# A change to a kernel

A Trainium2 kernel in raw Bass. Each change is traced through the code before it is run; then its result is given, and at the end why.

## The inputs

From the reference program:

~~~python
D_MODEL = 1024
BATCH = 1
SEQ = 1024
DEPTH = 1
D_MIX = D_MODEL
SB_HEAD_DIM = 64
D_SB = D_MIX // 2
SB_HEADS = D_SB // SB_HEAD_DIM
BLOCK_Q = 128
D_LRU = D_MIX // 4
LRU_BLOCKS = 4
LRU_BLOCK = D_LRU // LRU_BLOCKS
LRU_CONV_WIDTH = 4
LRU_C = 8.0
D_CONF = D_MIX // 4
CONF_CONV_WIDTH = 31
D_IN = 3 * D_SB + 2 * D_LRU + 2 * D_CONF
N_GROUPS = 4
EXPERTS_PER_GROUP = 8
N_EXPERTS = N_GROUPS * EXPERTS_PER_GROUP
TOP_K_FINE = 2
D_EXPERT = D_MODEL // 2
MOE_BLOCK = 256
EPS = 1e-6
DEPTH_2 = 2
GRID_W = 64
CTX_LEN = 256
DEEPNORM_ALPHA = (2 * DEPTH_2) ** 0.25
DEEPNORM_BETA = (8 * DEPTH_2) ** -0.25
LN_EPS = 1e-6
N_EVEN = (DEPTH_2 + 1) // 2
N_ODD = DEPTH_2 // 2
GLA_HEADS = 4
GLA_DK = 64
GLA_DV = 128
GLA_QK_W = GLA_HEADS * GLA_DK
GLA_V_W = GLA_HEADS * GLA_DV
GLA_GATE_RANK = 16
GLA_TAU = 16.0
GLA_CHUNK = 64
MLA_HEADS = 8
MLA_NOPE = 64
MLA_ROPE = 32
MLA_V = 64
MLA_Q_RANK = 256
MLA_KV_RANK = 128
MLA_V_W = MLA_HEADS * MLA_V
MLA_SCALE = (MLA_NOPE + MLA_ROPE) ** -0.5
def setup_inputs(seed=0):
    out = dict(first_inputs(seed))
    for name, value in second_inputs(seed + 1).items():
        if name != "x":
            out[name + "_2"] = value
    return out
def setup_inputs(seed=0):
    import zlib
    import numpy as np
    out = dict(_drawn_inputs(seed))
    spreads = {}
    factors = {'k_norm_g': 2.785,
     'lru_ba': 8.0,
     'lru_bx': 6.201,
     'conf_ln_b': 4.255,
     'conf_pw_b': 2.903,
     'ctx_2': 8.0,
     'c_ctx_2': 4.153,
     'ada_b_2': 5.148,
     'gla_b_2': 8.0,
     'gla_norm_g_2': 8.0,
     'mla_q_norm_g_2': 8.0,
     'mla_w_uq_2': 6.905,
     'mla_kv_norm_g_2': 8.0,
     'sgu_b_2': 4.841}
    for name, (base, spread) in spreads.items():
        noise = np.random.default_rng([zlib.crc32(name.encode()), seed]).standard_normal(out[name].shape)
        drawn = base * np.exp(spread * noise) if base else spread * noise
        out[name] = jnp.asarray(drawn.astype(out[name].dtype))
    for name, factor in factors.items():
        out[name] = (out[name] * factor).astype(out[name].dtype)
    return out
~~~

## The kernel

This version passes the check below. Parts that the changes do not touch are left out, as marked.

~~~python
from contextlib import ExitStack
import concourse.bass as bass
from concourse import mybir
F32 = mybir.dt.float32
F32R = mybir.dt.float32r
I32 = mybir.dt.int32
U32 = mybir.dt.uint32
ALU = mybir.AluOpType
ACT = mybir.ActivationFunctionType
AX = mybir.AxisListType.X
ADD, SUB, MUL, MAX, MIN = ALU.add, ALU.subtract, ALU.mult, ALU.max, ALU.min
EPS = 1e-6
# ... lines 13 to 15 left out
        self.sem, self.step, self.n, self.count = sem, step, 0, {}
    def up(self, *key):
        self.n += self.step
        assert not Signal.settled or self.count[key] == self.n, (self.sem, key)
        self.count[key] = self.n
        return self.sem, self.step
    def at(self, *key):
        return self.sem, self.count[key] if Signal.settled else self.count.get(key, 0)
# ... lines 24 to 26 left out
    def up(self, *key):
        return self.base.up(self.stage, *key)
    def at(self, *key):
        return self.base.at(self.stage, *key)
# ... lines 31 to 42 left out
    def wait_ge(self, sem, value):
        if value > self.had.get(id(sem), 0):
            self.had[id(sem)] = value
            self.e.wait_ge(sem, value)
    def then(self, ins, sig, *key):
        ins.then_inc(*sig.up(*key))
        self.wait_ge(*sig.at(*key))
class Ring:
    def __init__(self, banks):
        self.banks, self.bank, self.before, self.empty = banks, {}, {}, {}
        self.start()
    def start(self):
        self.at, self.held = {}, {}
    def take(self, key, order):
        n = self.at.get(order, 0)
        self.at[order] = n + 1
# ... lines 59 to 61 left out
        self.before[key] = self.held.get(b)
        self.held[b] = key
        return self.banks[b]
    def ps(self, *key):
        return self.banks[self.bank[key]]
    def emptied(self, *key):
        return self.empty.get(self.before[key], [])
    def frees(self, key, *counts):
        self.empty[key] = list(counts)
# ... lines 71 to 73 left out
T = 1024
NT = 8
D = 1024
CAP = 128
NEXP = 32
NOV = 15
NBLK = NEXP + NOV
K4 = 256
DFT_SCALE = float((T * 128.0) ** -0.5)
def constants():
# ... lines 84 to 87 left out
    parts = {
        "ident": s == t, "ones": s + t >= 0, "bd64": same, "sltu": s < t, "glaf": same & (s <= t), "glar": same & (s >= t),
    }
    ang = np.arange(128) * 2.0 * np.pi / 128
    c2 = np.arange(128)[:, None] * np.arange(128)[None, :] % 128
    parts["perm"] = (s // 32 == t // 32) & (s % 32 == (t + 16) % 32)
# ... lines 94 to 100 stand in the diff
    n = np.arange(T)
    a = np.concatenate([(n // 64).astype(np.float32)[:, None] * inv, (n % 64).astype(np.float32)[:, None] * inv], 1)
    a = a.astype(np.float32)
    cos, sin = np.cos(a).T, np.sin(a).T
    rope_c = np.tile(np.concatenate([cos, cos]), (4, 1))
# ... lines 106 to 112 left out
    return {
        "k_small": np.ascontiguousarray(np.concatenate(flat, 1)),
        "k_rope": np.stack([rope_c, rope_s]).astype(np.float32),
        "k_dft": cn.astype(np.float32),
    }
def build(nc, A, out):
# ... lines 119 to 125 stand in the diff
    NC = at
    ctx = ExitStack()
    with ctx:
# ... lines 129 to 135 stand in the diff
        sigs = []
        def sig(name, step=1):
            sigs.append(Signal(ctx.enter_context(nc.semaphore(name)), step))
            return sigs[-1]
        def load(name):
            return sig(name, 16)
        def mem(kb, shape, p=128):
            n = 1
            for s in shape:
                n *= s
            o = round(kb * K4)
            ap = MEM[0:p, o:o + n]
            if len(shape) == 2:
                ap = ap.rearrange("p (a b) -> p a b", a=shape[0])
            if len(shape) == 3:
                ap = ap.rearrange("p (a b c) -> p a b c", a=shape[0], b=shape[1])
            return ap
        rounds = {}
        def rounded(kb, n):
# ... lines 155 to 158 left out
        def cst(name):
            o, n = constants_at[name]
            return CS[:, o:o + n]
        small_at = [0]
# ... lines 163 to 169 stand in the diff
        def mm3(p, o, l, r, c, ls, rs, first, last):
            mm(p, o, l.hi[c][:, ls], r.hi[c][:, rs], first, False)
# ... lines 172 to 194 left out
        X = mem(0, [NT, D])
# ... lines 196 to 198 left out
        class Pieces:
            def __init__(self, name, pieces, loads):
# ... lines 201 to 203 left out
                slot = {}
# ... lines 205 to 209 left out
            def rows(self, kb, srcs, R, n):
# ... lines 211 to 231 left out
            def frees(self, i, count):
                self.free[i] = count
# ... lines 234 to 253 left out
        def piece(kb, src, col, n=256):
# ... lines 255 to 259 left out
        def proj3(p, key, w, col, src, t0, m=128, n=512):
# ... lines 261 to 275 left out
        class Turned:
# ... lines 277 to 337 left out
            def split_scalar(self, p):
                for q, c, m in self.blocks():
                    s_ = slice(512 * q, 512 * q + 128 * m)
# ... lines 341 to 356 left out
            def split_vector(self, p):
                p.wait_ge(*self.dve.at("norm", self.n // 2 * 2 - 1))
                for q, c, m in self.blocks():
                    s_ = slice(512 * q, 512 * q + 128 * m)
# ... lines 361 to 374 left out
        rows = mem(150, [256])
# ... lines 376 to 418 left out
            p.e.tensor_copy(ct, PB.ps("rows")[:, 0:94]).then_inc(*pro_dve.up("ct"))
# ... lines 420 to 448 left out
        in_pe, in_act, in_dve = sig("in_pe"), sig("in_act"), sig("in_dve")
# ... lines 450 to 694 left out
        AZ = (7,)
        def conf_tensor(p):
            for _ in range(62):
                yield
            for half in range(2):
                s0 = slice(512 * half, 512 * half + 512)
                cb = take(p, "cm", half, order=AZ)
# ... lines 702 to 707 left out
                cb = take(p, "cs", half, order=AZ)
# ... lines 709 to 715 left out
                for j in range(2):
                    cb = take(p, "cw", half, j, order=AZ)
# ... lines 718 to 792 left out
        def conf_pool(p):
            p.wait_ge(*pro_pe.at("rows"))
# ... lines 795 to 798 left out
        DV, DVD = mem(96, [NT, 512]), mem(TB, [NT, 512])
        STEP = rounded(162, 384)
        ITEMS = [(hp, qt) for hp in range(4) for qt in range(8)]
        N_AT = len(ITEMS)
        CHUNK = [(s, c) for s, (hp, qt) in enumerate(ITEMS) for c in range(1 + qt // 4)]
# ... lines 804 to 812 stand in the diff
        WL = [rounded(kb, 1024) for kb in (80, 84, 88, 92, 96, 100, 160, 164)]
# ... lines 814 to 823 stand in the diff
            p.wait_ge(*at_pe.at("t", N_AT - 1, 3))
            for i in range(NT):
                if i == 6:
                    p.wait_ge(*wo_dve.at(5))
                p.e.dma_start(X[:, i, :], xs[:, i, :]).then_inc(*x_in[i].up("again"))
        def steps_tensor(p):
            p.wait_ge(*at_act.at("step"))
# ... lines 831 to 856 left out
        def keys_tensor(p, s):
            hp, qt = ITEMS[s]
# ... lines 859 to 869 left out
        def turn_left_tensor(p, s):
            hp, qt = ITEMS[s]
# ... lines 872 to 881 left out
        def weighted_tensor(p, s):
            hp, qt = ITEMS[s]
# ... lines 884 to 890 left out
            for kb in range(2 * g + 2):
                parts = [(DV, 0, 256)] if kb < 2 * g else [(DVD, 0, 128), (DV, 128, 128)] if kb == 2 * g else [(DVD, 128, 128)]
# ... lines 893 to 898 left out
        def turn_left_copy(p, s):
            hp, qt = ITEMS[s]
# ... lines 901 to 934 left out
        def keep_scalar(p, s):
            hp, qt = ITEMS[s]
# ... lines 937 to 973 left out
        def left_vector(p, s):
            hp, qt = ITEMS[s]
            n = 128 * qt + 128
            p.wait_ge(*at_act.at("keep", CHUNK.index((s, qt // 4))))
            p.wait_ge(*at_pool.at("keep", s))
            for h in range(2):
                keep = KP[s % 3][:, h, 0:n][:, ::-1]
                p.e.tensor_tensor_scan(keep, keep, zero.broadcast_to([128, n]), 1.0, MUL, ADD).then_inc(*at_dve.up("left", s, h))
        def weighted_vector(p, s):
# ... lines 983 to 996 stand in the diff
                p.wait_ge(*at_act.at("keep", CHUNK.index((s, qt // 4))))
                p.e.affine_select(out=v, in_=v, compare_op=ALU.is_gt, fill=1.0, base=0, pattern=[[0, 2], [-1, 128]], channel_multiplier=1
                                  ).then_inc(*at_pool.up("keep", s))
# ... lines 1000 to 1067 left out
        def w_out_vector(p):
# ... lines 1069 to 1071 left out
            for i in range(NT):
                p.wait_ge(*x_in[i].at("again"))
                for q in range(2):
                    s_ = slice(512 * q, 512 * q + 512)
                    p.wait_ge(*wo_pe.at(i, q))
                    p.e.tensor_tensor(X[:, i, s_], PB.ps("wo", i, q), X[:, i, s_], ADD).then_inc(*wo_dve.up("x", i, q))
# ... lines 1078 to 1081 left out
                bn_row(p, n2_dve, i, X[:, i, :])
        ada_d = nc.dram_tensor("ada_d", [2, 2, 3072], F32).ap()
# ... lines 1084 to 1090 stand in the diff
        ada_pe, ada_act, ada_pool_ = sig("ada_pe"), sig("ada_act"), sig("ada_pool")
        def ada_pool(p):
# ... lines 1093 to 1102 left out
        def ada_fetch(p, i):
            g, k = i // 4, i % 4
            if i >= 5:
                p.wait_ge(*ada_pe.at(i - 5))
            if i == 5:
                p.wait_ge(*n2_pe.at("t", 0, 7))
                p.wait_ge(*h2_out.at(3))
# ... lines 1110 to 1127 left out
        def ada_tensor(p, i0, i1):
            for i in range(i0, i1):
                g, k = i // 4, i % 4
                ps = take_bank(p, 5 + g, "ada", g) if k == 0 else PB.ps("ada", g)
                if k == 0:
                    p.wait_ge(*ada_act.at("silu"))
                    p.wait_ge(*bias_in.at())
                    for j in range(4):
                        n = 4 * g + j
                        mm(p, ps[32 * j:32 * j + 32, :], cst("ident")[0:12, n:n + 1].broadcast_to([12, 32]), BIA, True, False)
                p.wait_ge(*ada_landed(i))
                for h in range(2):
                    for j in range(4):
                        last = mm(p, ps[32 * j:32 * j + 32, :], SCP[:, 2 * k + h, :], mem(ADA_AT[i][h], [2048])[:, 512 * j:512 * j + 512],
                                  False, k == 3 and h == 1)
                last.then_inc(*ada_pe.up(i))
        def ada_rows(p, g):
            p.wait_ge(*ada_pe.at(4 * g + 3))
            p.then(p.e.activation(ARW[g], PB.ps("ada", g), ACT.Copy), ada_act, "rows", g)
            PB.frees(("ada", g), ada_act.at("rows", g))
# ... lines 1148 to 1158 stand in the diff
        FEW = (0, 1, 2, 3, 4)
        wr_in, g2_in, h2_out, h2_rest_out = load("wr_in"), load("g2_in"), load("h2_out"), load("h2_rest_out")
        n2_pe, n2_act, n2_dve = sig("n2_pe"), sig("n2_act"), sig("n2_dve")
        def norm2_sync(p):
            p.wait_ge(*wo_pe.at(7, 1))
            p.e.dma_start(WR[:, :, 0:4], A["router_coarse"][0].rearrange("(p c) g -> p c g", c=8)).then_inc(*wr_in.up("c"))
# ... lines 1165 to 1172 stand in the diff
            p.wait_ge(*n2_act.at("rs"))
            p.wait_ge(*g2_in.at())
            for q in range(2):
                for j in range(4):
                    i = 4 * q + j
                    if i == 6:
                        p.wait_ge(*ada_pe.at(1))
                    p.e.scalar_tensor_tensor(H2[i], X[:, i, :], rs8[:, i:i + 1], G2R, MUL, MUL).then_inc(*n2_dve.up("h", i))
                for c in range(1, 8, 2):
                    p.wait_ge(*n2_pe.at("t", q, c))
                    p.e.tensor_copy(H2T[:, c, 512 * q:512 * q + 512], PB.ps("h2", q, c)).then_inc(*n2_dve.up("t", q, c))
                    PB.frees(("h2", q, c), n2_dve.at("t", q, c))
# ... lines 1185 to 1192 stand in the diff
                for j in range(4):
                    i = 4 * q + j
                    p.wait_ge(*n2_dve.at("h", i))
                    p.e.dma_start(h2d[128 * i:128 * i + 128, :], H2[i]).then_inc(*(h2_rest_out if q else h2_out).up(i))
                for c in range(0, 8, 2):
                    p.wait_ge(*n2_pe.at("t", q, c))
                    p.e.activation(H2T[:, c, 512 * q:512 * q + 512], PB.ps("h2", q, c), ACT.Copy).then_inc(*n2_act.up("t", q, c))
                    PB.frees(("h2", q, c), n2_act.at("t", q, c))
            p.wait_ge(*n2_pe.at("logits"))
# ... lines 1202 to 1204 left out
        def norm2_tensor(p):
            ada_tensor(p, 0, 2)
            for q in range(2):
                for c in range(8):
                    ps = take(p, "h2", q, c, order=FEW)
                    for j in range(4):
                        p.wait_ge(*n2_dve.at("h", 4 * q + j))
                        last = p.e.transpose(ps[:, 128 * j:128 * j + 128], H2[4 * q + j][:, c::8], cst("ident"))
                    last.then_inc(*n2_pe.up("t", q, c))
# ... lines 1214 to 1216 left out
            for c in range(8):
                for q in range(2):
                    p.wait_ge(*(n2_dve if c % 2 else n2_act).at("t", q, c))
                    last = mm(p, ps[64 * q:64 * q + 36, :], WR[:, c, :], H2T[:, c, 512 * q:512 * q + 512], c == 0, c == 7)
            last.then_inc(*n2_pe.up("logits"))
            p.wait_ge(*n2_act.at("logits"))
            for i in range(NT):
                q0 = 64 * (i // 4)
                ps = PB.ps("tokens", i // 4) if i % 4 else take(p, "tokens", i // 4, order=FEW)
# ... lines 1226 to 1232 stand in the diff
            for s in shape:
                n *= s
            ap = mem(rt_at[0], list(shape))
            rt_at[0] += n / 256
            return ap
        rt_pe, rt_act, rt_dve = sig("rt_pe"), sig("rt_act"), sig("rt_dve")
# ... lines 1239 to 1243 left out
        mc, ec, oc, sc, wg_ = tmp(8), tmp(8, 4), tmp(8, 4), tmp(8), tmp(8)
        mask, pen, LM = tmp(8, 32), tmp(8, 32), tmp(8, 32)
        m1, m2, o1, o2 = tmp(8), tmp(8), tmp(8, 32), tmp(8, 32)
        G1, G2 = small(8), small(8)
        e2, s2 = tmp(8), tmp(8)
# ... lines 1249 to 1269 stand in the diff
            for q in range(2):
                last = e.tensor_copy(L[:, 4 * q:4 * q + 4, :], PB.ps("tokens", q)[:, 0:144].rearrange("p (a b) -> p a b", a=4))
# ... lines 1272 to 1275 left out
            e.tensor_tensor(ec, LC, bcast(mc, 4), SUB).then_inc(*rt_dve.up("ec"))
            p.wait_ge(*rt_act.at("ec"))
# ... lines 1278 to 1302 left out
            p.wait_ge(*rt_pe.at("tot"))
# ... lines 1304 to 1312 left out
            p.then(e.tensor_tensor(BO, BO, cst("eidx"), SUB), rt_dve, "bo")
            p.wait_ge(*rt_pe.at("pos"))
# ... lines 1315 to 1317 left out
            p.then(e.tensor_tensor(OV, OV, BO.unsqueeze(1).broadcast_to([128, 8, 32]), MUL), rt_dve, "moved")
            p.then(e.tensor_tensor(PO, PO, OV, ADD), rt_dve, "slot")
            p.then(e.tensor_tensor(PO, PO, cst("eidx").unsqueeze(1).broadcast_to([128, 8, 32]), ADD), rt_dve, "place")
# ... lines 1321 to 1343 stand in the diff
            p.wait_ge(*rt_dve.at("d2"))
            p.e.activation(e2, e2, ACT.Exp).then_inc(*rt_act.up("e2"))
            for g in range(3):
                ada_rows(p, g)
        def router_tensor(p):
# ... lines 1349 to 1352 left out
            mm(p, ps[:, 0:256], cst("ones"), PR.rearrange("p a b -> p (a b)"), False, True).then_inc(*rt_pe.up("pos"))
            ps = take(p, "tot", order=FEW)
            p.wait_ge(*rt_dve.at("tot"))
# ... lines 1356 to 1374 stand in the diff
        for e in range(NEXP):
            turns += [(e, UW), (e + 1, GW), (e, DW)]
        pieces, place = [], {}
        for e, (nm, c, n) in turns:
            if e < NEXP:
                for q in range(2):
                    r = slice(c // 2 * q, c // 2 * q + c // 2)
                    place[nm, e, q] = len(pieces)
# ... lines 1383 to 1389 stand in the diff
        HTB = [mem(56, [4, 128]), mem(58, [4, 128])]
        YBE = [mem(60, [1024]), mem(192, [1024])]
        XH = [[rounded(o + 2 * q, 512) for q in range(4)] for o in (40, 176)]
# ... lines 1393 to 1403 stand in the diff
        def gather(p, n):
# ... lines 1405 to 1424 stand in the diff
            for e in range(NEXP):
                product_tensor(p, e, 1, (lambda: turn_tensor(p, e + 1)) if e + 1 < NEXP else None)
                if e + 1 < NEXP:
# ... lines 1428 to 1431 left out
        def turn_tensor(p, n):
            k = n % 2
            p.wait_ge(*rows_in[k].at(n))
            for q in range(2):
# ... lines 1436 to 1438 left out
                last.then_inc(*moe_pe.up("x", n, q))
        def product_tensor(p, n, v, middle):
            hi, lo = cols(XH[n % 2][0:2], 4), cols(XH[n % 2][2:4], 4)
            for q in range(2):
                i = place[("exp_w_gate", "exp_w_up")[v], n, q]
                if q == 0:
                    ps = take_bank(p, 2 + v, "gu", n, v)
                    p.wait_ge(*moe_dve.at("x", n, 1))
# ... lines 1447 to 1503 left out
        def product_scalar(p, n, v, middle):
# ... lines 1505 to 1508 left out
            if v == 0:
                p.wait_ge(*moe_pe.at("gu", n, 0, 1))
                if n >= 2:
                    p.wait_ge(*moe_dve.at("hd", n - 2))
                p.e.activation(SGB[n % 2], PB.ps("gu", n, 0), ACT.Silu).then_inc(*moe_act.up("silu", n))
                PB.frees(("gu", n, 0), moe_act.at("silu", n))
        def turn_hidden_scalar(p, n):
            p.wait_ge(*moe_pe.at("h", n))
            if n >= 2:
                p.wait_ge(*moe_pe.at("y", n - 2, 1, 1))
            p.e.activation(HH[n % 2][0], PB.ps("h", n), ACT.Copy).then_inc(*moe_act.up("h", n))
        def down_scalar(p, n):
            k = n % 2
            if n >= 2:
                p.wait_ge(*y_out[k].at(n - 2))
            for o in range(2):
# ... lines 1525 to 1532 stand in the diff
            product_vector(p, 0, 0, None)
            for e in range(NEXP):
                product_vector(p, e, 1, (lambda: turn_vector(p, e + 1)) if e + 1 < NEXP else None)
                if e + 1 < NEXP:
# ... lines 1537 to 1541 left out
        def turn_vector(p, n):
            for q in range(2):
                l = XH[n % 2][2 + q]
                p.wait_ge(*moe_act.at("x", n, q))
                if n >= 2:
                    p.wait_ge(*moe_pe.at("gu", n - 2, 1, 1))
                p.e.tensor_tensor(l, PB.ps("x", n, q), XH[n % 2][q].bitcast(F32), SUB).then_inc(*moe_dve.up("x", n, q))
                PB.frees(("x", n, q), moe_dve.at("x", n, q))
        def product_vector(p, n, v, middle):
# ... lines 1551 to 1554 left out
            if v == 1:
                p.wait_ge(*moe_pe.at("gu", n, 1, 1))
                p.wait_ge(*moe_act.at("silu", n))
                if n >= 2:
                    p.wait_ge(*moe_pe.at("h", n - 2))
                p.e.tensor_tensor(HDB[n % 2], PB.ps("gu", n, 1), SGB[n % 2], MUL).then_inc(*moe_dve.up("hd", n))
                PB.frees(("gu", n, 1), moe_dve.at("hd", n))
        def turn_hidden_vector(p, n):
            h, l = HH[n % 2]
            p.wait_ge(*moe_act.at("h", n))
            if n >= 2:
                p.wait_ge(*moe_pe.at("y", n - 2, 1, 1))
            p.e.tensor_tensor(l, PB.ps("h", n), h.bitcast(F32), SUB).then_inc(*moe_dve.up("h", n))
            PB.frees(("h", n), moe_dve.at("h", n))
        ov_pe, ov_act, ov_dve = sig("ov_pe"), sig("ov_act"), sig("ov_dve")
        ov_rows = [load("ov_rows0_in"), load("ov_rows1_in")]
        ov_w = [load("ov_gate_in"), load("ov_up_in"), load("ov_down_in")]
        ov_y = [load("ov_y0_out"), load("ov_y1_out")]
        past = sig("past_overflow")
        OVW = [mem(96, [8, 512]), mem(64, [8, 512]), mem(80, [4, 1024])]
        def overflow(p, name, body):
            p.wait_ge(*rt_dve.at("ei"))
            p.wait_ge(*moe_pe.at("y", NEXP - 1, 1, 1))
# ... lines 1578 to 1584 stand in the diff
                p.wait_ge(*ov_pe.at("y", NOV - 1, 1))
                for k in range(2):
                    p.wait_ge(*ov_y[k].at(NOV - 1 - (NOV - 1 - k) % 2))
# ... lines 1588 to 1599 left out
        def overflow_pool(p):
            for b in range(NOV):
                k = b % 2
# ... lines 1603 to 1610 stand in the diff
                p.wait_ge(*ov_rows[k].at(b))
                for q in range(2):
                    if b:
                        p.wait_ge(*ov_dve.at("x", b - 1, q))
# ... lines 1615 to 1617 left out
                for v in range(2):
                    p.wait_ge(*ov_w[v].at(b))
                    p.wait_ge(*ov_dve.at("x", b, 1))
                    if b:
                        p.wait_ge(*(ov_dve.at("hd", b - 1) if v else ov_act.at("silu", b - 1)))
# ... lines 1623 to 1625 left out
                p.wait_ge(*ov_dve.at("hd", b))
                if b:
                    p.wait_ge(*ov_act.at("h", b - 1))
# ... lines 1629 to 1632 left out
                p.wait_ge(*ov_act.at("h", b))
                for q in range(2):
                    if b:
                        p.wait_ge(*(ov_act if q else ov_dve).at("y", b - 1))
# ... lines 1637 to 1639 left out
        def overflow_scalar(p):
            for b in range(NOV):
                k = b % 2
                p.wait_ge(*ov_pe.at("gu", b, 0))
                if b >= 2:
                    p.wait_ge(*ov_dve.at("hd", b - 2))
                p.e.activation(SGB[k], banks[2], ACT.Silu).then_inc(*ov_act.up("silu", b))
# ... lines 1647 to 1649 left out
                p.e.activation(HTB[k], banks[4].rearrange("p (a b) -> p a b", a=4), ACT.Copy).then_inc(*ov_act.up("h", b))
                p.wait_ge(*ov_pe.at("y", b, 1))
# ... lines 1652 to 1660 stand in the diff
                for q in range(2):
                    p.wait_ge(*ov_pe.at("x", b, q))
                    if b >= 2:
                        p.wait_ge(*ov_pe.at("gu", b - 2, 1))
                    p.e.tensor_copy(XTB[k][:, 4 * q:4 * q + 4, :], banks[q].rearrange("p (a b) -> p a b", a=4)
                                    ).then_inc(*ov_dve.up("x", b, q))
                p.wait_ge(*ov_pe.at("gu", b, 1))
                p.wait_ge(*ov_act.at("silu", b))
                if b >= 2:
                    p.wait_ge(*ov_pe.at("h", b - 2))
                p.e.tensor_tensor(HDB[k], banks[3], SGB[k], MUL).then_inc(*ov_dve.up("hd", b))
                p.wait_ge(*ov_pe.at("y", b, 0))
# ... lines 1673 to 1698 stand in the diff
                p.e.dma_start(x2d[i], X[:, i, :]).then_inc(*x2_out.up(i))
        gbc, gnc, qnc, kvc = small(4), small(1), small(2), small(1)
        cols_in, mods_in = load("cols2_in"), load("mods_in")
        SH, SCL = {}, {}
        for key in ("l0", "c0", "l1"):
# ... lines 1704 to 1721 left out
        def mods_pool(p):
# ... lines 1723 to 1728 left out
            for key, l, r in (("l0", 0, 0), ("c0", 0, 1), ("l1", 1, 0)):
                p.e.dma_start(SH[key], ada_d[l, r, 0:1024].rearrange("(p c) -> p c", c=8)).then_inc(*mods_in.up(key, 0))
# ... lines 1731 to 1736 stand in the diff
        def even_norms_vector(p):
            p.wait_ge(*mods_in.at("l1", 1))
# ... lines 1739 to 1770 left out
        for n_, key in enumerate(plain):
# ... lines 1772 to 1820 left out
        def even_tensor(p, norms):
# ... lines 1822 to 1835 left out
            none = iter(())
# ... lines 1837 to 1849 left out
        def even_elementwise(p, who, split, norms):
# ... lines 1851 to 1871 left out
            none = iter(())
# ... lines 1873 to 2465 left out
        class Post:
# ... lines 2467 to 2527 left out
            def vector(self, p):
                self.before(p)
                p.wait_ge(*self.rows_in[0].at())
                for i in range(NT):
                    p.wait_ge(*self.arrived(i))
                    for q in range(2):
                        s_ = slice(512 * q, 512 * q + 512)
# ... lines 2535 to 2778 left out
        def out_of_dft(p, g_):
# ... lines 2780 to 2784 left out
            p.e.tensor_tensor(MINUS[g_], PLUS[g_], PB.ps("dft", g_, 1), SUB).then_inc(*od_dve.up("minus", g_))
# ... lines 2786 to 2797 left out
        def out_sync(p):
            for i in range(NT):
                p.wait_ge(*post1.pool.at("x", i))
                p.e.dma_start(od[:, i, :], X[:, i, :]).then_inc(*out_done.up(i))
            p.wait_ge(*out_done.at(7))
            p.wait_ge(*x2_out.at(7))
# ... lines 2804 to 2812 stand in the diff
        def sync(e):
# ... lines 2814 to 2827 left out
        def tensor(e):
# ... lines 2829 to 2833 left out
            attention_tensor(p, conf)
# ... lines 2835 to 2840 stand in the diff
            even_norms_tensor(p)
# ... lines 2842 to 2893 left out
        def gpsimd(e):
            p = On(e)
# ... lines 2896 to 2905 stand in the diff
        Signal.settled = False
# ... lines 2907 to 2912 left out
        block = ctx.enter_context(nc.Block())
# ... lines 2914 to 2934 left out
~~~

## The check

Each version is built for the chip and then run in the instruction-level simulator with its race detector on. The run must end, and the outputs must be finite and agree with the reference within bounds. A version can fail by a data race, a semaphore race, a deadlock, NaN or inf, wrong values, a read of memory that it has not written, or a refusal by the build. The simulator fills memory that was never written with NaN and refuses most reads of bytes that still belong to an earlier tile.

## Change 1, to the kernel above

~~~diff
--- before.py
+++ after.py
@@ -94,7 +94,8 @@
     u = np.arange(256)[None, :]
     parts["step"] = 1.0 * (s == u - 1) - 1.0 * (s == u)
     parts["iota"] = t + 0.0 * s
-    parts["tok"] = s + 128.0 * np.arange(8)[None, :]
+    token = s + 128.0 * np.arange(8)[None, :]
+    parts["row"] = np.repeat(2.0 * token + 1.0, 2, axis=1) + np.arange(16)[None, :] % 2
     parts["eidx"] = 128.0 * t[:, :32] + 0.0 * s
     parts["dftc"] = np.concatenate([np.cos(ang)[c2], np.sin(ang)[c2]], 1)
     inv = np.float32(10000.0) ** (-np.arange(8, dtype=np.float32) / 8)
@@ -119,7 +120,7 @@
     constants_at = {}
     at = 0
     for name, n in (("ident", 128), ("ones", 128), ("bd64", 128),
-                    ("sltu", 128), ("glaf", 128), ("glar", 128), ("perm", 128), ("step", 256), ("iota", 128), ("tok", 8), ("eidx", 32),
+                    ("sltu", 128), ("glaf", 128), ("glar", 128), ("perm", 128), ("step", 256), ("iota", 128), ("row", 16), ("eidx", 32),
                     ("dftc", 256)):
         constants_at[name] = (at, n)
         at += n
@@ -129,7 +130,7 @@
         MEM = ctx.enter_context(nc.sbuf_tensor("mem", [128, 401 * K4 // 2], F32))
         mem_at = nc.sbuf_base - 401 * K4 * 2
         CS = ctx.enter_context(nc.sbuf_tensor("cst", [128, NC - 256], F32))
-        SM = ctx.enter_context(nc.sbuf_tensor("small", [128, 540], F32))
+        SM = ctx.enter_context(nc.sbuf_tensor("small", [128, 534], F32))
         PSM = ctx.enter_context(nc.psum_tensor("psm", [128, 8, 512], F32))
         PB = Ring([PSM[:, i, :] for i in range(8)])
         banks = PB.banks
@@ -163,7 +164,7 @@
         def small(n):
             o = small_at[0]
             small_at[0] += n
-            assert small_at[0] <= 540, small_at
+            assert small_at[0] <= 534, small_at
             return SM[:, o:o + n]
         def mm(p, o, l, r, start, stop):
             return p.e.matmul(o, l, r, start=start, stop=stop, skip_group_check=True)
@@ -804,9 +805,7 @@
         TURNS = [(s, b) for s, (hp, qt) in enumerate(ITEMS) for b in range(1 + qt // 2)]
         at_pe, at_act, at_dve, at_pool = sig("at_pe"), sig("at_act"), sig("at_dve"), sig("at_pool")
         zero = small(1)
-        zrow = mem(44, [512])
-        ysl = nc.dram_tensor("ysl", [NBLK * 128, D], F32).ap()
-        ysl_zero, wo_in = load("ysl_zero"), [load("wo0_in"), load("wo1_in")]
+        wo_in = [load("wo0_in"), load("wo1_in")]
         w_o = A["w_out"][0].rearrange("(j p) n -> p j n", p=128)
         WO = [mem(kb, [1024]) for kb in (80, 84, 88, 92, 24, 28, 160, 164)]
         WH = [rounded(kb, 1024) for kb in (112, 128, 116, 132, 120, 136, 124, 140)]
@@ -814,10 +813,6 @@
         WO_HI = {12: 0, 14: 1, 20: 2, 22: 3, 27: 4, 29: 5}
         wo_act, wo_dve, wo_pe = [Later(x, "wo") for x in (at_act, at_dve, at_pe)]
         def attention_sync(p):
-            p.wait_ge(*at_pool.at("zrow"))
-            for b in range(NEXP, NBLK):
-                p.e.dma_start(ysl[128 * b:128 * b + 128, :].rearrange("p (q n) -> p q n", q=2),
-                              zrow.unsqueeze(1).broadcast_to([128, 2, 512])).then_inc(*ysl_zero.up(b))
             p.wait_ge(*at_pe.at("last", 7))
             for j in range(8):
                 p.e.dma_start(WO[j], w_o[:, j, :]).then_inc(*wo_in[j // 4].up(j))
@@ -983,14 +978,10 @@
             hp, qt = ITEMS[s]
             g, G = qt // 2, s // 2
             p.wait_ge(*at_pe.at("pv", G))
-            if hp == 3:
-                p.wait_ge(*ysl_zero.at(NBLK - 1))
             p.e.tensor_copy(YT[:, hp, 256 * g:256 * g + 256], PB.ps("pv", G)[:, 0:256]).then_inc(*at_dve.up("y", G))
             PB.frees(("pv", G), at_dve.at("y", G))
         def attention_pool(p):
             conf_pool(p)
-            p.wait_ge(*in_pe.at("v", 7))
-            p.e.memset(zrow, 0.0).then_inc(*at_pool.up("zrow"))
             for s in range(N_AT):
                 hp, qt = ITEMS[s]
                 v = KP[s % 3][:, :, 128 * qt:128 * qt + 128]
@@ -1084,7 +1075,7 @@
         cnd = small(16)
         SCP = mem(192.5, [8, 32])
         BIA = mem(62, [512], p=12)
-        ARW = [mem(49 + 2 * g, [512]) for g in range(3)]
+        ARW = [mem(kb, [512]) for kb in (32, 51.5, 53.5)]
         ADA_AT = [(144, 152), (184.5, 104), (64, 72), (80, 88), (160, 168), (112, 120), (184.5, 176), (64, 72), (80, 88), (160, 168), (112, 120),
                   (184.5, 176)]
         cond_in, bias_in, ada_out = load("cond_in"), load("ada_bias_in"), load("ada_out")
@@ -1148,11 +1139,10 @@
             for j in range(4):
                 n = 4 * g + j
                 p.e.dma_start(ada_d[n // 6, :, 512 * (n % 6):512 * (n % 6) + 512], ARW[g][32 * j:32 * j + 2, :]).then_inc(*ada_out.up(n))
-        h2d = nc.dram_tensor("h2d", [T + 1, D], F32).ap()
-        std = nc.dram_tensor("std", [NBLK * 128, 1], I32).ap()
+        h2d = nc.dram_tensor("h2d", [T, D], F32).ap()
+        y2d = nc.dram_tensor("y2d", [2 * T, D], F32).ap()
         H2T = mem(128, [8, T])
         WR = mem(33, [8, 36])
-        zr = mem(56, [1024], p=1)
         G2R = mem(196, [1024])
         H2 = [mem(kb, [D]) for kb in (112, 116, 120, 124, 96, 100, 104, 108)]
         LT = mem(60, [512])
@@ -1165,8 +1155,6 @@
             p.e.dma_start(WR[:, :, 4:36], A["router_fine"][0].rearrange("(p c) g -> p c g", c=8)).then_inc(*wr_in.up("all"))
             p.e.dma_start(BIA, A["ada_b_2"].rearrange("l (h n) -> (l h) n", n=512)).then_inc(*bias_in.up())
         def norm2_vector(p):
-            p.wait_ge(*wo_pe.at(7, 1))
-            p.e.memset(zr, 0.0).then_inc(*n2_dve.up("zr"))
             p.wait_ge(*n2_dve.at("mv", 7))
             p.then(p.e.tensor_tensor(sq8, mvv[:, :, 0], mvv[:, :, 0], MUL), n2_dve, "sq")
             p.e.tensor_tensor(sq8, sq8, mvv[:, :, 1], ADD).then_inc(*n2_dve.up("ms"))
@@ -1185,8 +1173,6 @@
         def norm2_scalar(p):
             ada_silu(p)
             p.e.preload_act_table_set(LN_EXP)
-            p.wait_ge(*n2_dve.at("zr"))
-            p.e.dma_start(h2d[T:T + 1, :], zr).then_inc(*h2_out.up("pad"))
             p.wait_ge(*n2_dve.at("ms"))
             rsqrt(p, rs8, sq8, 1, n2_act, "rs").then_inc(*n2_act.up("rs"))
             for q in range(2):
@@ -1226,7 +1212,7 @@
                 last = p.e.transpose(ps[:, 36 * (i % 4):36 * (i % 4) + 36], LT[q0:q0 + 36, 128 * (i % 4):128 * (i % 4) + 128],
                                      cst("ident")[q0:q0 + 36, q0:q0 + 36])
             last.then_inc(*n2_pe.up("tokens"))
-            ada_tensor(p, 4, 12)
+            ada_tensor(p, 4, 9)
         rt_at = [34.5]
         def tmp(*shape):
             n = 1
@@ -1249,21 +1235,22 @@
         OO, PR, TOT = tmp(8, 32), tmp(8, 32), tmp(32)
         NV, NVI, CN, ON, BO = tmp(32), tmp(32), tmp(32), tmp(32), tmp(32)
         PO, OV, PS_ = tmp(8, 32), tmp(8, 32), tmp(8, 2)
-        POSI = small(16).bitcast(I32).rearrange("p (a b) -> p a b", a=8)
-        TOKI = small(8).bitcast(I32)
         EB, EF = tmp(15, 32), tmp(16)
         EI = small(16).bitcast(I32)
-        INI = mem(60, [128], p=NBLK).bitcast(I32)
-        STI = mem(60.5, [128], p=NBLK).bitcast(I32)
-        STF = mem(61, [128], p=NBLK)
-        TAB = small(NBLK).bitcast(I32)
-        std_init, std_set, std_in = load("std_init"), load("std_set"), load("std_in")
+        SLOT, BLK, RH, SL = tmp(16), tmp(16), mem(56, [16, NBLK]), mem(34.5, [16, 128])
+        ROW, TOK = tmp(NBLK), tmp(NBLK)
+        TABS = small(2 * NBLK).bitcast(I32)
+        TAB, TROW = TABS[:, 0:NBLK], TABS[:, NBLK:2 * NBLK]
         def onehot(p, o, i, v, n, iota, idx, *key):
             p.then(p.e.tensor_tensor(o, i, bcast(v, n), ALU.is_equal), rt_dve, "eq", *key)
             p.then(p.e.tensor_scalar(o, o, -64.0, 64.0, MUL, ADD), rt_dve, "far", *key)
             p.then(p.e.tensor_tensor(o, o, iota, ADD), rt_dve, "at", *key)
             p.then(p.e.tensor_reduce(idx, o, AX, MIN), rt_dve, "first", *key)
             p.then(p.e.tensor_tensor(o, iota, bcast(idx, n), ALU.is_equal), rt_dve, "hot", *key)
+        def whole(p, o, i, n, *key):
+            p.then(p.e.tensor_scalar(o, i, 1.0 / n, -0.5 * (n - 1) / n, MUL, ADD), rt_dve, "middle", *key)
+            p.then(p.e.tensor_scalar(o, o, 12582912.0, None, ADD), rt_dve, "rounded", *key)
+            p.then(p.e.tensor_scalar(o, o, 12582912.0, None, SUB), rt_dve, "whole", *key)
         def router_vector(p):
             e = p.e
             p.wait_ge(*n2_pe.at("tokens"))
@@ -1321,23 +1308,34 @@
             for k, o in enumerate((o1, o2)):
                 p.then(e.tensor_tensor(OV, PO, o, MUL), rt_dve, "of", k)
                 p.then(e.tensor_reduce(PS_[:, :, k], OV, AX, ADD), rt_dve, "pos", k)
-            e.tensor_copy(POSI, PS_).then_inc(*rt_dve.up("posi"))
-            e.tensor_copy(TOKI, cst("tok")).then_inc(*rt_dve.up("toki"))
+            place_ = PS_.rearrange("p a b -> p (a b)")
+            whole(p, BLK, place_, 128, "block")
+            e.scalar_tensor_tensor(SLOT, BLK, -128.0, place_, MUL, ADD).then_inc(*rt_dve.up("slot in block"))
+            p.then(e.tensor_tensor(RH, cst("iota")[:, 0:NBLK].unsqueeze(1).broadcast_to([128, 16, NBLK]),
+                                   BLK.unsqueeze(2).broadcast_to([128, 16, NBLK]), ALU.is_equal), rt_dve, "in block")
+            e.tensor_tensor(RH, RH, cst("row").unsqueeze(2).broadcast_to([128, 16, NBLK]), MUL).then_inc(*rt_dve.up("row in block"))
+            p.wait_ge(*rt_dve.at("slot in block"))
+            for i in range(4):
+                s_ = slice(4 * i, 4 * i + 4)
+                e.tensor_tensor(SL[:, s_, :], cst("iota").unsqueeze(1).broadcast_to([128, 4, 128]),
+                                SLOT[:, s_].unsqueeze(2).broadcast_to([128, 4, 128]), ALU.is_equal).then_inc(*rt_dve.up("in slot", i))
             io15 = cst("iota")[:, 0:15].unsqueeze(2).broadcast_to([128, 15, 32])
             p.then(e.tensor_tensor(EB, NVI.unsqueeze(1).broadcast_to([128, 15, 32]), io15, ALU.is_le), rt_dve, "eb")
             p.then(e.tensor_reduce(EF[:, 0:15], EB, AX, ADD), rt_dve, "ef")
             p.then(e.tensor_scalar(EF[:, 0:15], EF[:, 0:15], 31.0, None, MIN), rt_dve, "ef31")
             p.then(e.tensor_copy(EF[:, 15:16], NVI[:, 31:32]), rt_dve, "en")
             e.tensor_copy(EI, EF).then_inc(*rt_dve.up("ei"))
-            e.memset(INI, T).then_inc(*rt_dve.up("ini"))
         def table_vector(p):
+            p.wait_ge(*rt_pe.at("tab"))
+            ps = PB.ps("tab")[:, 0:NBLK]
+            p.then(p.e.tensor_scalar(ROW, ps, 0.0, 8192.0, ALU.is_equal, MUL), rt_dve, "none")
+            p.then(p.e.scalar_tensor_tensor(ROW, ps, -1.0, ROW, ADD, ADD), rt_dve, "row")
+            PB.frees(("tab",), rt_dve.at("row"))
+            whole(p, TOK, ROW, 2, "token")
+            p.e.tensor_copy(TAB, TOK).then_inc(*rt_dve.up("tab"))
+            p.e.tensor_copy(TROW, ROW).then_inc(*rt_dve.up("rows"))
             for i in range(3):
                 WE.split_vector(p, i)
-            p.wait_ge(*std_in.at())
-            p.e.tensor_copy(STF, STI).then_inc(*rt_dve.up("stf"))
-            p.wait_ge(*rt_pe.at("tab"))
-            p.e.tensor_copy(TAB, PB.ps("tab")[:, 0:NBLK]).then_inc(*rt_dve.up("tab"))
-            PB.frees(("tab",), rt_dve.at("tab"))
         def router_scalar(p):
             p.wait_ge(*rt_dve.at("ec"))
             p.e.activation(ec, ec, ACT.Exp).then_inc(*rt_act.up("ec"))
@@ -1356,19 +1354,16 @@
             mm(p, ps[:, 0:32], cst("ones"), TOT, True, True).then_inc(*rt_pe.up("tot"))
         def table_tensor(p):
             ps = take(p, "tab", order=FEW)
-            p.wait_ge(*rt_dve.at("stf"))
-            p.e.transpose(ps[:, 0:NBLK], STF, cst("ident")[0:NBLK, 0:NBLK]).then_inc(*rt_pe.up("tab"))
-        def router_pool(p):
-            p.wait_ge(*rt_dve.at("ini"))
-            p.e.dma_start(std[:, :].rearrange("(b s) o -> b (s o)", s=128), INI).then_inc(*std_init.up())
-            p.wait_ge(*rt_dve.at("toki"))
-            p.wait_ge(*std_init.at())
-            for i in range(NT):
-                for k in range(2):
-                    p.e.indirect_dma_start(out=std[:, :], out_offset=bass.IndirectOffsetOnAxis(ap=POSI[:, i, k:k + 1].bitcast(U32), axis=0),
-                                           in_=TOKI[:, i:i + 1], in_offset=None).then_inc(*std_set.up(i, k))
-            p.wait_ge(*std_set.at(7, 1))
-            p.e.dma_start(STI, std[:, :].rearrange("(b s) o -> b (s o)", s=128)).then_inc(*std_in.up())
+            for i in range(16):
+                p.wait_ge(*rt_dve.at("row in block"))
+                p.wait_ge(*rt_dve.at("in slot", i // 4))
+                last = mm(p, ps[:, 0:NBLK], SL[:, i, :], RH[:, i, :], i == 0, i == 15)
+            last.then_inc(*rt_pe.up("tab"))
+        def rows_pool(p):
+            p.wait_ge(*n2_dve.at("h", 7))
+            p.e.memset(XGB[0], 0.0).then_inc(*moe_pool.up(0))
+            p.wait_ge(*ada_pe.at(11))
+            p.e.memset(XGB[1], 0.0).then_inc(*moe_pool.up(1))
         RING = [96, 64, 80, 112, 128, 144, 160]
         GW, UW, DW = ("exp_w_gate", 8, 512), ("exp_w_up", 8, 512), ("exp_w_down", 4, 1024)
         turns = [(0, GW)]
@@ -1383,7 +1378,7 @@
                     pieces.append((RING[len(pieces) % len(RING)], [(A[nm][0, e].rearrange("(p c) n -> p c n", c=c)[:, r, :], 0, n)],
                                    c // 2, n))
         WE = Pieces("experts", pieces, slot_in)
-        XGB = [mem(32, [1024]), mem(36, [1024])]
+        XGB = [mem(196, [1024]), mem(188, [1024])]
         XTB = [mem(40, [8, 128]), mem(44, [8, 128])]
         SGB = [mem(48, [512]), mem(50, [512])]
         HDB = [mem(52, [512]), mem(54, [512])]
@@ -1393,11 +1388,11 @@
         HH = [[rounded(o + 2 * q, 512) for q in range(2)] for o in (56, 184)]
         rows_in = [load("rows0_in"), load("rows1_in")]
         y_out = [load("y0_out"), load("y1_out")]
-        moe_pe, moe_act, moe_dve = sig("moe_pe"), sig("moe_act"), sig("moe_dve")
+        moe_pe, moe_act, moe_dve, moe_pool = sig("moe_pe"), sig("moe_act"), sig("moe_dve"), sig("moe_pool")
         def cols(parts, n):
             return [x[:, 128 * c:128 * c + 128] for x in parts for c in range(n)]
         def experts_sync(p):
-            first = {0: [n2_pe.at("t", 1, 7), h2_rest_out.at(7), ysl_zero.at(NBLK - 1)], 1: [ada_pe.at(7)], 2: [ada_pe.at(8)],
+            first = {0: [n2_pe.at("t", 1, 7), h2_rest_out.at(7)], 1: [ada_pe.at(7)], 2: [ada_pe.at(8)],
                      3: [ada_pe.at(10)], 4: [n2_pe.at("logits")], 5: [n2_pe.at("logits")], 6: [ada_pe.at(9)]}
             for i in range(len(pieces)):
                 WE.fetch(p, i, *first.get(i, []))
@@ -1405,20 +1400,29 @@
             k = n % 2
             if n >= 2:
                 p.wait_ge(*moe_pe.at("x", n - 2, 1))
+            p.wait_ge(*moe_pool.at(k))
             p.e.indirect_dma_start(out=XGB[k], out_offset=None, in_=h2d,
-                                   in_offset=bass.IndirectOffsetOnAxis(ap=TAB[:, n:n + 1].bitcast(U32), axis=0)
-                                   ).then_inc(*rows_in[k].up(n))
+                                   in_offset=bass.IndirectOffsetOnAxis(ap=TAB[:, n:n + 1].bitcast(U32), axis=0),
+                                   bounds_check=T - 1, oob_is_err=False).then_inc(*rows_in[k].up(n))
+        def scatter(p, n):
+            k = n % 2
+            p.wait_ge(*rt_dve.at("rows"))
+            p.wait_ge(*moe_act.at("y", n, 1))
+            p.e.indirect_dma_start(out=y2d, out_offset=bass.IndirectOffsetOnAxis(ap=TROW[:, n:n + 1].bitcast(U32), axis=0),
+                                   in_=YBE[k], in_offset=None, bounds_check=2 * T - 1, oob_is_err=False).then_inc(*y_out[k].up(n))
         def experts_pool(p):
             p.wait_ge(*rt_dve.at("tab"))
             p.wait_ge(*h2_out.at(3))
             p.wait_ge(*h2_rest_out.at(7))
-            p.wait_ge(*rt_act.at("e2"))
             gather(p, 0)
             gather(p, 1)
             mods_pool(p)
             for e in range(2, NEXP):
                 p.wait_ge(*moe_dve.at("hd", e - 2))
                 gather(p, e)
+                scatter(p, e - 2)
+            for e in range(NEXP - 2, NEXP):
+                scatter(p, e)
         def experts_tensor(p):
             turn_tensor(p, 0)
             product_tensor(p, 0, 0, None)
@@ -1525,8 +1529,6 @@
                 p.wait_ge(*moe_pe.at("y", n, 1, o))
                 p.e.activation(YBE[k][:, 512 * o:512 * o + 512], PB.ps("y", n, o), ACT.Copy).then_inc(*moe_act.up("y", n, o))
                 PB.frees(("y", n, o), moe_act.at("y", n, o))
-            p.wait_ge(*moe_act.at("y", n, 1))
-            p.e.dma_start(ysl[128 * n:128 * n + 128, :], YBE[k]).then_inc(*y_out[k].up(n))
         def experts_vector(p):
             p.wait_ge(*ada_out.at(11))
             turn_vector(p, 0)
@@ -1578,7 +1580,6 @@
             p.wait_ge(*moe_act.at("y", NEXP - 1, 1))
             for k in range(2):
                 p.wait_ge(*y_out[k].at(NEXP - 2 + k))
-            p.wait_ge(*ysl_zero.at(NBLK - 1))
             had = dict(p.had)
             with p.e.If(p.e.value_load(EI[0:1, 15:16], min_val=0, max_val=15) > 0):
                 body(p)
@@ -1603,8 +1604,17 @@
                 if b >= 2:
                     p.wait_ge(*ov_pe.at("x", b - 2, 1))
                 p.e.indirect_dma_start(out=XGB[k], out_offset=None, in_=h2d,
-                                       in_offset=bass.IndirectOffsetOnAxis(ap=TAB[:, NEXP + b:NEXP + b + 1].bitcast(U32), axis=0)
-                                       ).then_inc(*ov_rows[k].up(b))
+                                       in_offset=bass.IndirectOffsetOnAxis(ap=TAB[:, NEXP + b:NEXP + b + 1].bitcast(U32), axis=0),
+                                       bounds_check=T - 1, oob_is_err=False).then_inc(*ov_rows[k].up(b))
+                if b:
+                    overflow_scatter(p, b - 1)
+            overflow_scatter(p, NOV - 1)
+        def overflow_scatter(p, b):
+            k = b % 2
+            p.wait_ge(*ov_act.at("y", b))
+            p.wait_ge(*ov_dve.at("y", b))
+            p.e.indirect_dma_start(out=y2d, out_offset=bass.IndirectOffsetOnAxis(ap=TROW[:, NEXP + b:NEXP + b + 1].bitcast(U32), axis=0),
+                                   in_=YBE[k], in_offset=None, bounds_check=2 * T - 1, oob_is_err=False).then_inc(*ov_y[k].up(b))
         def overflow_tensor(p):
             for b in range(NOV):
                 k = b % 2
@@ -1652,9 +1662,6 @@
                 if b >= 2:
                     p.wait_ge(*ov_y[k].at(b - 2))
                 p.e.activation(YBE[k][:, 512:1024], banks[6], ACT.Copy).then_inc(*ov_act.up("y", b))
-                p.wait_ge(*ov_act.at("y", b))
-                p.wait_ge(*ov_dve.at("y", b))
-                p.e.dma_start(ysl[128 * (NEXP + b):128 * (NEXP + b) + 128, :], YBE[k]).then_inc(*ov_y[k].up(b))
         def overflow_vector(p):
             for b in range(NOV):
                 k = b % 2
@@ -1673,26 +1680,22 @@
                 if b >= 2:
                     p.wait_ge(*ov_y[k].at(b - 2))
                 p.e.tensor_copy(YBE[k][:, 0:512], banks[5]).then_inc(*ov_dve.up("y", b))
-        CB = [mem(32 + 4 * i, [1024]) for i in range(8)]
-        cb_in = [load(f"cb{i}_in") for i in range(8)]
+        CB = [mem(32 + 8 * i, [2, 1024]) for i in range(4)]
+        cb_in = [load(f"cb{i}_in") for i in range(4)]
         x2d = nc.dram_tensor("x2d", [NT, 128, D], F32).ap()
         x2_out, cb_dve = load("x2_out"), sig("cb_dve")
-        def combine_pool(p):
-            p.wait_ge(*rt_dve.at("posi"))
-            for k in range(16):
-                i, q = k // 2, k % 2
-                if k >= 8:
-                    p.wait_ge(*cb_dve.at(k - 8))
-                p.e.indirect_dma_start(out=CB[k % 8], out_offset=None, in_=ysl,
-                                       in_offset=bass.IndirectOffsetOnAxis(ap=POSI[:, i, q:q + 1].bitcast(U32), axis=0)
-                                       ).then_inc(*cb_in[k % 8].up(k))
+        def combine_sync(p):
+            for i in range(NT):
+                if i >= 4:
+                    p.wait_ge(*cb_dve.at(2 * i - 7))
+                p.e.dma_start(CB[i % 4], y2d[256 * i:256 * i + 256, :].rearrange("(p k) d -> p k d", k=2)).then_inc(*cb_in[i % 4].up(i))
         def combine_vector(p):
             for k in range(16):
                 i, q = k // 2, k % 2
                 if q:
                     p.wait_ge(*cb_dve.at(k - 1))
-                p.wait_ge(*cb_in[k % 8].at(k))
-                p.e.scalar_tensor_tensor(X[:, i, :], CB[k % 8], (G1, G2)[q][:, i:i + 1], X[:, i, :], MUL, ADD).then_inc(*cb_dve.up(k))
+                p.wait_ge(*cb_in[i % 4].at(i))
+                p.e.scalar_tensor_tensor(X[:, i, :], CB[i % 4][:, q, :], (G1, G2)[q][:, i:i + 1], X[:, i, :], MUL, ADD).then_inc(*cb_dve.up(k))
         def combine_scalar(p):
             for i in range(NT):
                 p.wait_ge(*cb_dve.at(2 * i + 1))
@@ -1731,6 +1734,7 @@
                 p.e.dma_start(SCL[key], ada_d[l, r, 1024:2048].rearrange("(p c) -> p c", c=8)).then_inc(*mods_in.up(key, 1))
         def even_sync(p):
             p.e.dma_start(CXR, A["ctx_2"][0].rearrange("(t p) d -> p t d", p=128)).then_inc(*ctx_in.up())
+            combine_sync(p)
             first = {0: [nC.all_there()], 3: []}
             for i in range(len(WV.pieces)):
                 WV.fetch(p, i, *first.get(i, []))
@@ -2804,9 +2808,6 @@
             p.wait_ge(*x3_out.at(7))
             p.wait_ge(*h2_out.at(3))
             p.wait_ge(*h2_rest_out.at(7))
-            p.wait_ge(*ysl_zero.at(NBLK - 1))
-            p.wait_ge(*std_init.at())
-            p.wait_ge(*std_set.at(7, 1))
             p.wait_ge(*ada_out.at(11))
             for k in range(2):
                 p.wait_ge(*y_out[k].at(NEXP - 2 + k))
@@ -2835,6 +2836,7 @@
             w_out_tensor(p)
             norm2_tensor(p)
             router_tensor(p)
+            ada_tensor(p, 9, 12)
             table_tensor(p)
             experts_tensor(p)
             overflow(p, "tensor", overflow_tensor)
@@ -2896,10 +2898,9 @@
             prologue_pool(p)
             attention_pool(p)
             ada_pool(p)
-            router_pool(p)
+            rows_pool(p)
             experts_pool(p)
             overflow(p, "gpsimd", overflow_pool)
-            combine_pool(p)
             up_pool_copies(p)
             post0.pool_rows(p)
             post1.pool_rows(p)
~~~

### Trace

1. Hunks, in order.
- Constant `tok` (8) becomes `row` (16); `SM` goes 540 to 534.
- `ysl`, `zrow`, `ysl_zero` and their waits go from sync, vector and pool.
- `ARW` moves to 32, 51.5, 53.5 KB.
- `h2d` loses its pad row, `y2d` [2048, D] appears, `zr` goes.
- `ada_tensor` is split into 4..8 and 9..11, the latter after `router_tensor`.
- `SLOT`, `BLK`, `RH` (56), `SL` (34.5), `ROW`, `TOK`, `TAB` and `TROW` replace the DRAM table `std`.
- `table_tensor` becomes 16 matmuls.
- `XGB` moves to 196 and 188, zeroed by pool (`moe_pool`).
- Gathers get a bounds check; pool scatters expert and overflow rows to `y2d`.
- `combine_sync` loads `CB` in four 8 KB slots.
- The final waits and engine lists follow.

2. Space. Constants from the list: 7*128+256+128+32+16 = 1328 floats in `CS` (5312 bytes), formerly 5280. `SM` is 2136 bytes, formerly 2160. `MEM` is 51328 floats, 205312 bytes. The sum is 212760 bytes against about 208 KiB, and it still fits if each tensor is padded to 32 bytes. Inside `SM`, `POSI` 16 + `TOKI` 8 + `TAB` 47 = 71 becomes 94. The total of the other `small` calls is left out, so the assert cannot be evaluated.

3. Do the numbers decode properly? For place v = 128b+r, `whole` forms b + r/128 - 127/256, between b-0.497 and b+0.497. Adding 12582912 rounds at spacing 1, and the subtraction gives b. `SLOT` = v - 128b = r. `row` at index 2i+k is 2(128i+p)+1+k, and `place_` flattens a, b as 2i+k too. The matmul of `SL[:, i, :]` [128 tokens, 128 slots] with `RH[:, i, :]` [128, 47] gives slot by block, 47 columns in one bank. Sixteen terms start at i == 0 and stop at 15; at most one is nonzero per cell.

4. Sentinels. An empty cell gives 0, so `ROW` = 8192-1 = 8191 and `TOK` = round(4095.25) = 4095, both above their bounds 2047 and 1023. A filled cell gives 2t+k; halving and subtracting 0.25 gives t-0.25 or t+0.25, both rounding to t. The one-added encoding separates token 0, choice 0 from an empty cell. The loads read `y2d` row 256i+2p+k as partition p, choice k, which matches `G1`/`G2`.

5. Is a skipped slot unwritten memory? `memset(XGB[0])` and `memset(XGB[1])` precede the first gathers through `p.wait_ge(*moe_pool.at(k))`. Later gathers leave old finite rows in skipped partitions, and their outputs are skipped by the scatter. `XGB[0]` 196..200 lies over `G2R`, and `n2_dve.at("h", 7)` ends its last read. `XGB[1]` 188..192 lies under the ada piece at 184.5..192.5, and `ada_pe.at(11)` closes that.

6. DVE chain. `PS_` is waited by `then`. `BLK` is complete after "whole". `RH` is written with `then` before the in-place multiply. `SLOT` precedes "in block" on the same semaphore, so it is complete before `SL`. PE waits for "row in block" and each "in slot" quarter. DVE reading PSUM in `table_vector` is behind `rt_pe.at("tab")`.

7. Overlaps. `SL` covers 34.5..42.5, the first 2048 tmp floats. The declarations shown from `mc` to `s2` take 1400 floats, and the left-out logits `L` add at least 288, so `NV` begins at 2232 or later and everything later used lies above `SL`. `PR` can overlap it, but DVE waited for `rt_pe.at("pos")`. The `e2` read feeding the gates is on left-out lines before this point. `RH` ends at 58.94, below `LT` at 60. `ARW[0]` 32..34 overlaps `WR` at 33, dead after "logits", which scalar waited for.

8. Could `ROW` be overwritten while the `TROW` copy reads it? Of the `rt_dve` counts, the gather waits only for "tab". `XH[0]` spans 40..48 and `SGB[0]` 48..50. With 288 leading floats `ROW` starts at float 3448, 8 below the 48 KB point; the left-out declarations decide whether any of it falls in `XH`. For `SGB[0]`, silu(0) follows PE's wait for `moe_dve.at("x", 0, 1)`, which DVE issues after the copy. For the `XH` part, a DRAM gather and PE transposes would stand between. This remains a small residue.

9. PE reorder. Bank 7 is taken for ada 8 before the router; router and table use banks 0 to 4. Scalar issues the `ec` and `e2` exponentials before `ada_rows`, so `ada_pe.at(11)` does not hold the router. Pool runs `rows_pool` after `ada_pool`, and no DVE router step waits on it. No cycle.

10. Expert loop. At e=2 pool issues gather 2 after hd(0), then scatter 0 after `moe_act.at("y", 0, 1)`. That output needs rows 0 and 1, already issued. `down_scalar` for n waits `y_out[k].at(n-2)` before writing `YBE[k]`, so one scatter per semaphore is in flight. At the end scatters 30 and 31 follow gather 31. Scatters on k=0 and k=1 may overlap in time, but their valid rows 2t+k are distinct, and the invalid ones are skipped. The Trainium skill demands unique indices within one scatter, which holds for the valid rows.

11. Overflow. Pool issues gather b then scatter b-1, the last after the loop. Scatter waits both halves, `ov_act` and `ov_dve` "y". Writers of `YBE[k]` wait `ov_y[k].at(b-2)`, issued in iteration b-1. `HTB[k]` reuse is covered because scalar itself waited `ov_pe.at("y", b-2, 1)`. No loop of waits.

12. Combine. Load i=4 waits `cb_dve.at(1)`, i=7 waits `cb_dve.at(7)`: both reads of the slot. Last slot ends at 64 KB. The `y_out` waits sit in `overflow`, and so does the `ov_y` wait; sync's call to it is on left-out lines. `up_pool_copies` formerly followed pool's `cb_dve` waits, and its own waits are left out as well.

13. Removed waits. Pool loses `in_pe.at("v", 7)`, but `affine_select` still waits `at_act` "keep". Vector loses `wo_pe.at(7, 1)` in `norm2_vector`, already waited in `w_out_vector`. `attention_sync` keeps `at_pe.at("last", 7)`.

14. The forecast is a pass. The riskiest new access is the gather into an `XGB` whose skipped partitions hold no new row; the `moe_pool` wait closes it. Residual risk is a race through the `TROW` copy, sync's combine loads or `up_pool_copies`, or the `small` total.

Verdict before the run: it passes the check (chance of passing: 75 in 100).

### Result

The version passed the check. It also gave the right result on a Trainium2 chip.

## Why change 1 passed

A near version produced NaN or inf:

~~~text
NonfiniteError: y2d has 1024 nan elements, 0.390625%
~~~

From that version to this one:

~~~diff
--- before.py
+++ after.py
@@ -1250,6 +1250,6 @@
         def whole(p, o, i, n, *key):
             p.then(p.e.tensor_scalar(o, i, 1.0 / n, -0.5 * (n - 1) / n, MUL, ADD), rt_dve, "middle", *key)
-            p.then(p.e.tensor_scalar(o, o, 8388608.0, None, ADD), rt_dve, "rounded", *key)
-            p.then(p.e.tensor_scalar(o, o, 8388608.0, None, SUB), rt_dve, "whole", *key)
+            p.then(p.e.tensor_scalar(o, o, 12582912.0, None, ADD), rt_dve, "rounded", *key)
+            p.then(p.e.tensor_scalar(o, o, 12582912.0, None, SUB), rt_dve, "whole", *key)
         def router_vector(p):
             e = p.e
~~~

The easiest break is the rounding in `whole`. `BLK` comes from v/128 - 127/256. In block 0, that is negative for slots 0 to 63, from -0.49609375 up to -0.00390625.

The near version adds 8388608, which is 2^23. Just below 2^23 fp32 spacing is 0.5, so slots 0 to 31 (values under -0.25) give -0.5 instead of 0. No column of `iota` equals -0.5, so `RH` has no entry for that choice. The cell in the table stays 0, `ROW` becomes 8191, and `bounds_check=2 * T - 1` skips the scatter. The choice's row of `y2d` is never written and still holds the simulator's NaN.

The message fits: 1024 elements are one row, and 0.390625% of 262144 elements is one of the 256 rows that one load in `combine_sync` reads. Which row it is, is not printed.

12582912 is 1.5 * 2^23, with spacing 1 on both sides, so every value within 0.49609375 of b gives b. The `TOK` use was safe either way: its only negative input, -0.25, is a tie that goes to 2^23.

The deciding rule is fp32 spacing, applied to the code. The Trainium skill gives VectorE's compute as fp32; the message confirms the missing row.

The trace in hindsight. The forecast was right. Step 3 decided it: it took 12582912, stated spacing 1, and recovered b over the whole interval, which is what the near version loses. It did not single out the negative values of block 0, where the constant matters most. Step 4's sentinels recount correctly (8191, 4095.25 to 4095). 

Steps 2, 7, 8 and 12 left points to left-out lines: the `small` total, the leading floats before `mc`, the `TROW` copy, and sync's waits with `up_pool_copies`. The pass settles the `small` assert, and shows the simulator reporting no race in the others. The chip's right result is one observation, not a proof of their ordering.

To carry over. When rounding is done by adding and subtracting a large fp32 constant, check the smallest, possibly negative, input: 2^23 has spacing 0.5 just below it, while 1.5 * 2^23 has spacing 1 on both sides. Where the result selects rows to scatter, follow a wrong value to the row that then stays unwritten.
